# A change to a kernel

A Trainium2 kernel in raw Bass. Each change is traced through the code before it is run; then its result is given, and at the end why.

## The inputs

From the reference program:

~~~python
D_MODEL = 1024
BATCH = 1
SEQ = 256
DEPTH = 2
GRID_W = 64
CTX_LEN = 256
N_MIXERS = 2
N_A_LAYERS = (DEPTH + 1) // 2
N_B_LAYERS = DEPTH // 2
D_FF = 2816
N_MOD = 9
EPS = 1e-6
ROPE_BASE = 10000.0
Q_BLOCK = 128
NEG_INF = -1e30
A_HEADS = 8
A_HEAD_DIM = 64
A_V_DIM = 2 * A_HEAD_DIM
A_QKV_COLS = 3 * A_HEADS * A_V_DIM
A_WIDTH = A_HEADS * A_V_DIM
B_Q_HEADS = 16
B_KV_HEADS = 4
B_HEAD_DIM = 64
B_GROUP = B_Q_HEADS // B_KV_HEADS
B_QKV_COLS = (B_Q_HEADS + 2 * B_KV_HEADS) * B_HEAD_DIM
B_WIDTH = B_Q_HEADS * B_HEAD_DIM
WINDOW = 128
BAND_BLOCK = 128
HEAD_DIM = 64
NORM_EPS = 1e-6
RWKV_HEADS = 8
RWKV_WIDTH = RWKV_HEADS * HEAD_DIM
RWKV_DECAY_RANK = 64
RWKV_ICLR_RANK = 64
RWKV_GATE_RANK = 128
RWKV_GN_EPS = 64e-5
NSA_Q_HEADS = 8
NSA_KV_GROUPS = 2
NSA_CMP_LEN = 32
NSA_CMP_STRIDE = 16
NSA_CMP_HIDDEN = 256
NSA_SEL_BLOCK = 64
NSA_SEL_TOPN = 16
NSA_WINDOW = 512
NSA_FORCE_SCORE = 1e9
SWA_Q_HEADS = 8
SWA_KV_HEADS = 2
SWA_WINDOW = 128
REL_BUCKETS = 32
PEER_HEADS = 8
def setup_inputs(seed=0):
    out = dict(first_inputs(seed))
    for name, value in second_inputs(seed + 1).items():
        if name != "x":
            out[name + "_2"] = value
    return out
def setup_inputs(seed=0):
    import zlib
    import numpy as np
    out = dict(_drawn_inputs(seed))
    spreads = {}
    factors = {'b_q_gain': 6.371,
     'b_k_gain': 6.087,
     'b_sink': 8.0,
     'ln2_w_2': 3.203,
     'lnf_w_2': 2.844,
     'rwkv_k_k_2': 4.841,
     'rwkv_ln_w_2': 4.67,
     'rwkv_ln_b_2': 4.17,
     'nsa_pe_k_2': 7.796,
     'swa_sinks_2': 7.122}
    for name, (base, spread) in spreads.items():
        noise = np.random.default_rng([zlib.crc32(name.encode()), seed]).standard_normal(out[name].shape)
        drawn = base * np.exp(spread * noise) if base else spread * noise
        out[name] = __import__('jax').numpy.asarray(drawn.astype(out[name].dtype))
    for name, factor in factors.items():
        out[name] = (out[name] * factor).astype(out[name].dtype)
    return out
~~~

## The kernel

This version passes the check below. Parts that the changes do not touch are left out, as marked.

~~~python
import math
from contextlib import ExitStack
import numpy as np
import concourse.bass as bass
from concourse import mybir
P = 128
F32 = mybir.dt.float32
F32R = mybir.dt.float32r
U32 = mybir.dt.uint32
I32 = mybir.dt.int32
ALU = mybir.AluOpType
ACT = mybir.ActivationFunctionType
AX = mybir.AxisListType.X
D = 1024
DC = D // P
LAT, CTX = 256, 256
TOK = LAT + CTX
FF = 2816
# ... lines 19 to 21 left out
HD = 64
SCALE = HD ** -0.5
NEG = -1e30
A_HEADS = 8
LAM_INIT = 0.8 - 0.6 * math.exp(0.0)
B_HEADS, B_KV = 16, 4
# ... lines 28 to 37 left out
QT = LAT // P
W_TILE = 16
W_SLOTS = 3
GROUP = W_TILE // 2
SPLITS = 4
# ... lines 43 to 47 left out
IN = dict(rw=0, nq=1792, nkc=2304, nvc=2432, nks=2560, nvs=2688, nkw=2816, nvw=2944, ngate=3072,
          sq=3096, sk=3608, sv=3736, gates=3864)
MIX_ORDER = (12, 13, 4, 5, 6, 7, 0, 1, 2, 3, 8, 9, 10, 11)
AFTER_MIX = {6: "rwkv_wa", 0: "rwkv_g2"}
def ABREAST_OF(which, layer):
# ... lines 53 to 58 stand in the diff
        if len(plan) % W_TILE + width > W_TILE:
# ... lines 60 to 86 left out
    def square(name, layer, cols, rows=D, abreast=1):
        for k in range(rows // P):
            for c in cols[:abreast]:
                add(name, layer, k * P, c)
        for c in cols[abreast:]:
            for k in range(rows // P):
# ... lines 93 to 104 stand in the diff
    ffn("pre", 1)
    align()
    square("b_w_qkv", 0, B_COLS, abreast=2)
# ... lines 108 to 148 left out
PLAN = weight_plan()
# ... lines 150 to 154 left out
ADA_BLOCKS = NMOD * DC
# ... lines 156 to 164 left out
    at, out = 0, {}
# ... lines 166 to 190 left out
        at, w = CONST_AT[name]
# ... lines 192 to 198 left out
    rot = np.zeros((P, P))
# ... lines 200 to 235 left out
    for n, last in enumerate((256, 128)):
# ... lines 237 to 241 left out
    def __init__(self, sem, unit=1):
        self.sem, self.unit, self.seen = sem, unit, {}
    def due(self, eng, n=1):
        self.seen[id(eng)] = self.seen.get(id(eng), 0) + n
        return self.unit * self.seen[id(eng)]
class Ring:
    def __init__(self, full, free, bufs):
        self.full, self.free, self.bufs = full, free, bufs
        self.claimed, self.taken = 0, 0
    def given_back(self, n=1):
        return max(self.claimed + n - len(self.bufs), 0)
    def filled(self, n=1):
        return self.taken + n
    def coming(self):
        return self.bufs[self.claimed % len(self.bufs)]
    def claim(self):
        self.claimed += 1
        return self.bufs[(self.claimed - 1) % len(self.bufs)]
    def take(self):
        self.taken += 1
        return self.bufs[(self.taken - 1) % len(self.bufs)]
def model_kernel(nc, wstream, adastream, adafirst, cond, cond_cols, vecs, consts, onehots, tokens, peer_uv, out):
    ctx = ExitStack()
    with ctx:
        def sem(name):
            return ctx.enter_context(nc.semaphore(name))
        def sb(name, shape, dt=F32):
            return ctx.enter_context(nc.sbuf_tensor(name, shape, dt))
        def signal(name, unit=1):
            return Signal(sem(name), unit)
        def ring(name, bufs):
            return Ring(sem(name + "_full"), sem(name + "_free"), bufs)
        xT = sb("xT", [P, DC, TOK])
        hT = sb("hT", [P, DC, TOK])
        wt = sb("wt", [P, W_SLOTS, W_TILE * P])
        ada_t = sb("ada_t", [P, 2, D])
# ... lines 278 to 281 left out
        rstd = sb("rstd", [P, TOK])
        small = sb("small", [P, 64])
        mini = sb("mini", [P, 784])
# ... lines 285 to 298 left out
        ps = ctx.enter_context(nc.psum_tensor("ps", [P, 8, 512], F32))
        def const(name, i=0, w=None):
            at, width = CONST_AT[name]
            w = w or width
            return cst[:, at + i * w:at + (i + 1) * w]
        def v(name, i=0, w=1):
            at = VEC_AT[name][0] + i
            return vec[:, at:at + w]
        ident, ones, bones = const("ident"), const("ones"), const("bones")
        eps = const("eps")
        class Carve:
            def __init__(self, at=0):
                self.at = at
# ... lines 312 to 349 left out
        D_ = ring("psd", [ps[:, i, :] for i in range(4)])
        A_ = ring("psa", [ps[:, 4 + i, :] for i in range(4)])
# ... lines 352 to 357 left out
            def __init__(self, eng, chain):
                self.eng, self.chain, self.n = eng, chain, 0
            def __call__(self, ins):
                self.reached(self.mark(ins))
            def mark(self, ins):
                self.n += 1
                ins.then_inc(self.chain, 1)
                return self.n
            def reached(self, n):
                self.eng.wait_ge(self.chain, n)
        IN_ROWS = (3, 4, 5)
        class Weights:
            def __init__(self, pe):
                self.pe, self.at, self.owed, self.tile, self.used = pe, 0, 0, None, 0
# ... lines 372 to 402 left out
            def close(self):
                if self.tile is not None:
                    self.pe.drain()
                    self.pe.sem_inc(w_free, self.owed + 1)
                    self.owed, self.tile = 0, None
# ... lines 408 to 420 left out
        def pe_project(pe, W, mm, name, l, cols, T, ring_of, src, parts_ready=False):
# ... lines 422 to 439 left out
        def act_part(act, k, T, square=square_of):
            act.wait_ge(res_ready.sem, res_ready.due(act))
            act.activation(square(k, T), xT[:, k, 0:T], ACT.Square).then_inc(part_ready.sem, 1)
        def dve_part(dve, step, k, T, square=square_of, summed=SUMMED):
# ... lines 444 to 456 left out
        def pe_parts(pe, mm, T, idle=0, square=square_of, summed=SUMMED):
# ... lines 458 to 476 left out
        def act_rsqrt(act, step, out_, in_, scale, bias):
            step(act.activation(out_, in_, ACT.Ln, bias=bias, scale=scale))
            step(act.activation(out_, out_, ACT.Exp, scale=-0.5))
# ... lines 480 to 500 left out
        def dve_residual(dve, step, m, l, which, T, last, nxt=None, square=square_of, summed=SUMMED):
# ... lines 502 to 519 left out
        SPLIT_END = 2 * DC * TOK + 2 * SPLITS * GROUP * P
# ... lines 521 to 532 left out
        h_hi_ready = signal("h_hi_ready")
        raw_ready = signal("raw_ready")
# ... lines 535 to 541 left out
            def __init__(self, act, groups, begun=0, ahead=SPLITS):
                self.act, self.left = act, list(groups)[begun:]
                for _ in range(ahead - begun):
                    self.ahead()
            def ahead(self):
                if self.left:
                    g = self.left.pop(0)
                    n = NTH[g // 2]
                    self.act.wait_ge(w_full[n % W_SLOTS], 16 * (n // W_SLOTS + 1))
                    self.act.wait_ge(split_ring.free, split_ring.given_back())
                    hi, _ = split_ring.claim()
                    self.act.activation(hi, raw_group(g), ACT.Copy).then_inc(w_hi_ready.sem, 1)
        split_done = [0]
        class SplitLo:
            def __init__(self, dve, step, groups, begun=0, ahead=SPLITS):
                self.dve, self.step, self.left = dve, step, list(groups)[begun:]
                for _ in range(ahead - begun):
                    self.ahead()
# ... lines 560 to 573 left out
            def __init__(self, pe, W):
                self.pe, self.W, self.group, self.owed = pe, W, None, 0
# ... lines 576 to 589 left out
            def mm(self, o, pairs, start, stop, inc):
                for i, (a, b) in enumerate(pairs):
                    ins = self.pe.matmul(o, a, b, start=start and i == 0, stop=stop and i == len(pairs) - 1)
                if inc is not None:
                    ins.then_inc(inc, 1)
                elif self.owed and not start:
                    ins.then_inc(split_ring.free, 1)
                    self.owed -= 1
            def close(self):
                self.pe.drain()
                self.pe.sem_inc(split_ring.free, self.owed + 1)
# ... lines 601 to 603 left out
        def three(a, b):
            return (a[0], b[0]), (a[0], b[1]), (a[1], b[0])
        def h_parts(k, t0, t1):
            return h_hi[:, k, t0:t1], h_lo[:, k, t0:t1]
        def pe_by_chunk(pe, SW, columns, T, key, before=lambda k: None, amid=lambda k: None, behind=lambda k: None):
# ... lines 609 to 630 left out
        def pe_split_project(pe, SW, name, cols, T, r, abreast=0, before=lambda k: None):
# ... lines 632 to 750 left out
        def act_split_norm(act, groups, l, sub, T, abreast=False):
# ... lines 752 to 762 left out
        def dve_split_norm(dve, step, groups, l, sub, T, abreast=False):
# ... lines 764 to 788 left out
        def pe_ffn(pe, W, mm, which, l, T, idle=0, first=False):
            SW = SplitWeights(pe, W)
# ... lines 791 to 829 left out
        def act_ffn(act, step, which, l, sub, T, following, first=False):
# ... lines 831 to 864 left out
        def dve_ffn(dve, step, which, l, sub, T, following, ada=(), nxt=None, first=False):
# ... lines 866 to 885 left out
            for g in range(2 * ABREAST, 2 * HALF_GROUPS):
# ... lines 887 to 892 left out
                for m in added_at(g):
# ... lines 894 to 911 stand in the diff
            pe.wait_ge(A_.free, A_.given_back())
            mm(A_.claim()[:, 0:T], bones, sq[:, 0:T]).then_inc(A_.full, 1)
        def pe_rot(pe, mm):
            pe.wait_ge(qn_ring.full, qn_ring.filled())
            qn = qn_ring.take()
            pe.wait_ge(D_.free, D_.given_back())
            mm(D_.claim()[:, 0:LAT], const("rot"), qn).then_inc(D_.full, 1)
        def act_squared(act, step, T):
# ... lines 920 to 923 left out
            raw, sq = raw_ring.claim(), sqh_ring.claim()
# ... lines 925 to 937 left out
        def dve_normed(dve, step, out_, gain, T):
# ... lines 939 to 941 left out
            raw, r, qn = raw_ring.take(), rs_ring.take(), qn_ring.claim()
# ... lines 943 to 949 left out
            step(dve.tensor_tensor(out_[:, 0:LAT], qn, const("cos"), ALU.mult))
            dve.sem_inc(qn_ring.full, 1)
        def dve_turned(dve, step, out_):
            dve.wait_ge(D_.full, D_.filled())
            bank = D_.take()
            o = out_[:, 0:LAT]
            step(dve.tensor_tensor(tmp_a[:, 0:LAT], bank[:, 0:LAT], const("sin"), ALU.mult))
# ... lines 957 to 1004 stand in the diff
            weights = dve_split_norm(dve, step, A_QKV, 0, 1, TOK)
            def values(half):
                for t in range(4):
# ... lines 1008 to 1135 stand in the diff
                    k0, k1 = keys_of(A_UNITS[i][1])
# ... lines 1137 to 1142 stand in the diff
                    dve.wait_ge(SA.raised, u + 1)
                    dve.reciprocal(rs, rs).then_inc(a_inverse, 1)
                if i >= LAG + 2:
# ... lines 1146 to 1165 stand in the diff
            SW = SplitWeights(pe, W)
            pe_split_project(pe, SW, "a_w_o", range(0, D, P), TOK, D_, 4, lambda k: pe_head_sum(pe, mm, k + 2))
            SW.close()
# ... lines 1169 to 1189 stand in the diff
                if m:
# ... lines 1191 to 1193 left out
        def dve_a_out(dve, step):
            weights = SplitLo(dve, step, with_next(groups_of("a_w_o", 0, D), ffn_groups("post", 0)), ahead=1)
            for h in range(A_HEADS + 1):
                if h < A_HEADS:
                    dve.wait_ge(rso_ring.full, rso_ring.filled())
# ... lines 1199 to 1201 left out
                    dve.sem_inc(rso_ring.free, 1)
# ... lines 1203 to 1228 left out
        B_PAIRS = [(u, q) for u in range(B_HEADS // 2) for q in range(QT)]
        KV_COLS = 256 // P
        B_OUTS = [(kB[:, i], v("b_k_gain"), TOK) for i in range(KV_COLS)] + [(qB[:, i], b_gain, LAT) for i in range(8)]
        DOUBLED_AT = (4, 5)
        def pe_b_qkv(pe, W, mm):
            SW = SplitWeights(pe, W)
            n = len(B_OUTS)
            def values(ks):
                for k in ks:
                    w = SW.next("b_w_qkv", 0, k * P, D + 256, width=2)
                    for t in range(4):
                        SW.mm(banks[t][:, 0:256], three(h_parts(k, t * P, (t + 1) * P), w), k == 0, k == DC - 1,
                              D_.full if k == DC - 1 else None)
# ... lines 1242 to 1962 left out
            def values(banks, c, width, ks, full, weights=W.next):
                for k in ks:
                    w = weights("w_in", l, k * P, c, width=width)
                    for t in range(2):
                        mm(banks[t][:, 0:width * P], hT[:, k, t * P:(t + 1) * P], w, k == 0, k == DC - 1,
                           full if k == DC - 1 else None)
# ... lines 1969 to 2140 left out
        def bias_of(base, u, q):
            return biasT[:, base + 2 * u:base + 2 * u + 2, P * (1 - q):2 * P]
        def blocks_of(kind, q):
# ... lines 2144 to 2150 stand in the diff
            place = [0, None]
# ... lines 2152 to 2162 left out
            for i in range(n + LAG + 1):
# ... lines 2164 to 2187 left out
                if i > LAG:
                    w = i - LAG - 1
                    kind, u, q = N_PAIRS[w]
                    values, cmp = values_in[kind], kind == "nsa"
                    f = slice((u // 2) * HD, (u // 2 + 1) * HD)
                    t = n_turned[w % 3]
                    pe.wait_ge(SN.kept, base + w + 1)
                    if w:
                        pe.wait_ge(SN.stored, base + w)
# ... lines 2197 to 2201 left out
                    for b, (j, k) in enumerate(blocks):
                        last = b == len(blocks) - 1
                        for x in range(2):
                            mm(n_values[x * HD:(x + 1) * HD, 0:P], values[j][:, k, f], t[:, x, b, :], not cmp and b == 0,
                               last, SN.valued if last and x else None)
# ... lines 2207 to 2213 stand in the diff
                    kind, _, q = N_PAIRS[w]
                    nb = len(blocks_of(kind, q))
                    act.wait_ge(SN.turned, base + w + 1)
                    act.activation(n_turned[w % 3][:, :, 0:nb, :],
                                   ps[:, 4:6, 0:nb * P].rearrange("p x (a b) -> p x a b", b=P),
                                   ACT.Copy).then_inc(SN.kept, 1)
                if i < n and i % 2:
                    act.wait_ge(F_.full, F_.filled())
                    act.activation(gate_a[:, i // 2, :], F_.take()[:, 0:LAT], ACT.Copy).then_inc(F_.free, 1)
                if i < n:
                    kind, u, q = N_PAIRS[i]
                    parts = PARTS[kind]
                    nk = (q + 1) * P
                    s, e, st = n_scores[i % 3], n_probs[i % 3], st2[:, i % 8]
                    act.wait_ge(SN.peaked, base + i + 1)
                    for x in range(2):
                        for j in range(parts):
                            c = x * parts + j
                            ins = act.activation(e[:, x, j, 0:nk], s[:, x, j, 0:nk], ACT.Exp, bias=st[:, 0, c:c + 1],
                                                 accum_out=st[:, 1, c:c + 1])
                    if kind == "swa":
                        ins = act.activation(st[:, 2, 0:2], st[:, 2, 0:2], ACT.Exp)
                    ins.then_inc(SN.raised, 1)
        def dve_rel(dve, step, l):
            bases, outs = dict(nsa=0, swa=8), dict(nsa=ob, swa=oc)
# ... lines 2239 to 2245 stand in the diff
                    kw, uw, qw = N_PAIRS[w]
                    dve.wait_ge(SN.valued, base + w + 1)
                    dve.tensor_copy(outs[kw][:, uw, qw * P:(qw + 1) * P], n_values[:, 0:P]).then_inc(SN.stored, 1)
                if i < n:
                    kind, u, q = N_PAIRS[i]
                    parts = PARTS[kind]
                    nk = (q + 1) * P
                    s, st = n_scores[i % 3], st2[:, i % 8]
                    dve.wait_ge(SN.scored, base + i + 1)
                    if kind == "nsa":
                        b = n_banks[i % 2].rearrange("p x (j k) -> p x j k", j=2)[:, :, :, 0:nk]
                        bias = bias_of(bases[kind], u, q).unsqueeze(2).to_broadcast([P, 2, 2, nk])
# ... lines 2258 to 2304 left out
        def pe_merge(pe, W, mm, l):
            SW = SplitWeights(pe, W)
# ... lines 2307 to 2530 left out
        E_.at = 12 * P * DC
# ... lines 2532 to 2645 left out
        def act_peer_query(act, step, w=LAT):
# ... lines 2647 to 2809 left out
        def dve_peer(dve, step, l, base):
# ... lines 2811 to 2814 left out
            for i, (t, h) in enumerate(HEADS):
# ... lines 2816 to 2833 left out
                if (t, h) == (1, 1):
                    dve_peer_out(dve, step, 0, base + SLOTS)
            dve_peer_out(dve, step, 1, base + N_SLOTS)
        block = ctx.enter_context(nc.Block())
# ... lines 2838 to 2844 stand in the diff
        def _(pe):
            W = Weights(pe)
            mm = make_mm(pe, W)
            def b_out():
                pe_bias(pe, mm)
                SW = SplitWeights(pe, W)
                pe.wait_ge(D_.free, D_.given_back())
                keep_on(pe, D_.coming(), 4)
                pe_split_project(pe, SW, "b_w_o", range(0, D, P), LAT, D_, 4)
                SW.close()
                pe_parts(pe, mm, LAT, 4, b_square, DC // 2)
# ... lines 2856 to 2863 stand in the diff
                lambda: pe_b_qkv(pe, W, mm),
# ... lines 2865 to 2887 left out
        def _(act):
            step = Stepper(act, act_chain)
            def b_out():
# ... lines 2891 to 2905 left out
                scaled(DC - 2)
# ... lines 2907 to 2914 stand in the diff
                lambda: act_b_qkv(act, step),
# ... lines 2916 to 2936 left out
        def _(dve):
            step = Stepper(dve, dve_chain)
            def b_out():
                dve_bias(dve, step)
                weights = SplitLo(dve, step, with_next(groups_of("b_w_o", 0, D), ffn_groups("post", 1)), ahead=1)
                for k in range(DC):
                    dve.wait_ge(h_hi_ready.sem, h_hi_ready.due(dve))
# ... lines 2944 to 2947 left out
                for m in range(DC):
                    weights.ahead()
# ... lines 2950 to 2957 stand in the diff
                lambda: dve_b_qkv(dve, step),
# ... lines 2959 to 2979 left out
        def _(pool):
            step = Stepper(pool, pool_chain)
# ... lines 2982 to 2989 stand in the diff
                    pool_b_attend(pool)
# ... lines 2991 to 2997 left out
# ... lines 2998 to 3003 stand in the diff
# ... lines 3004 to 3009 left out
        def _(sp):
            sp.dma_start(cst[:, 0:N_FIRST], consts[:, 0:N_FIRST]).then_inc(ones_loaded, 16)
            sp.dma_start(mini[:, 4 * P:6 * P], cond_cols).then_inc(cols_loaded, 16)
# ... lines 3013 to 3069 left out
        at, w = VEC_AT[name]
# ... lines 3071 to 3105 left out
    first = by_row[:, :, :2].transpose(3, 1, 0, 2, 4).reshape(DC, P, DC * 2 * P)
# ... lines 3107 to 3130 left out
~~~

## The check

Each version is built for the chip and then run in the instruction-level simulator with its race detector on. The run must end, and the outputs must be finite and agree with the reference within bounds. A version can fail by a data race, a semaphore race, a deadlock, NaN or inf, wrong values, a read of memory that it has not written, or a refusal by the build. The simulator fills memory that was never written with NaN and refuses most reads of bytes that still belong to an earlier tile.

## Change 1, to the kernel above

~~~diff
--- before.py
+++ after.py
@@ -53,6 +53,7 @@
     columns = [(half, j) for j in range(ABREAST) for half in range(2)]
     return columns[:-1] if (which, layer) == ("pre", 0) else columns
 B_COLS = [D, D + P, *range(0, D, P)]
+A_COLS = [at for h in range(A_HEADS) for at in (h * P, D + h * P)]
 def weight_plan():
     plan = []
     def add(name, layer, row, col, width=1):
@@ -93,12 +94,11 @@
                 add(name, layer, k * P, c)
     ffn("pre", 0)
     align()
-    square("a_w_qkv", 0, range(0, 2 * D - P, P), abreast=2)
     for half in range(2):
-        if half:
-            square("a_w_qkv", 0, [2 * D - P])
+        square("a_w_qkv", 0, A_COLS[2 * half:2 * half + 2], abreast=2 * (1 - half))
         for k in range(DC):
             add("a_w_qkv", 0, k * P, 2 * D + half * 512, 4)
+    square("a_w_qkv", 0, A_COLS[4:])
     align()
     square("a_w_o", 0, range(0, D, P), abreast=4)
     ffn("post", 0)
@@ -894,18 +894,20 @@
                     dve_residual(dve, step, m, l, sub, T, g >= HALF_GROUPS, nxt)
                 dve_ada(dve, step, ada[g])
         M = Carve(SPLIT_END)
-        qT, kT = M(8, TOK), M(8, TOK)
         vA = M(4, D)
-        oT = hT
+        oT = M(8, TOK)
+        qk = [M(2, TOK) for _ in range(2)]
+        a_probs = [M(2, TOK) for _ in range(2)] + [ada_t[:, i, :].rearrange("p (c k) -> p c k", c=2) for i in range(2)]
+        turned = [a.rearrange("p (a b) -> p a b", b=P) for a in (rstd[:, :], mini[:, 0:TOK])]
+        nmax, rsum = (mini[:, TOK + 16 * i:TOK + 16 * (i + 1)].rearrange("p (a b) -> p a b", b=2) for i in range(2))
         raw_ring = ring("raw", [hT[:, i, :] for i in (0, 1)])
         sqh_ring = ring("sqh", [hT[:, i, :] for i in (2, 3)])
         rs_ring = ring("rs", [hT[:, i, :] for i in (4, 5)])
         qn_ring = ring("qn", [hT[:, 6, i * LAT:(i + 1) * LAT] for i in range(2)])
         a_gain = small[:, 9:10]
         tmp_a, tmp_b = hT[:, 7, 0:LAT], hT[:, 7, LAT:TOK]
-        O_ = Carve(SPLIT_END)
-        sqo_ring = ring("sqo", [O_(TOK) for _ in range(2)])
-        rso_ring = ring("rso", [O_(TOK) for _ in range(2)])
+        sqo_ring = ring("sqo", [hT[:, i, :] for i in (0, 1)])
+        rso_ring = ring("rso", [hT[:, i, :] for i in (2, 3)])
         def pe_sum(pe, mm, T):
             pe.wait_ge(sqh_ring.full, sqh_ring.filled())
             sq = sqh_ring.take()
@@ -957,48 +959,228 @@
             dve.sem_inc(qn_ring.free, 1)
             dve.sem_inc(D_.free, 1)
             step(dve.tensor_tensor(o, o, tmp_a[:, 0:LAT], ALU.add))
-        A_COLS = 2 * D // P
-        A_OUTS = [(qT[:, i], a_gain) for i in range(8)] + [(kT[:, i], v("a_k_gain")) for i in range(8)]
-        def pe_a_qkv(pe, W, mm):
+        lam_sum, lam_exp = signal("lam_sum"), signal("lam_exp")
+        def act_lambda(act, step):
+            act.wait_ge(lam_sum.sem, lam_sum.due(act))
+            step(act.activation(small[:, 4:6], small[:, 2:4], ACT.Exp))
+            act.sem_inc(lam_exp.sem, 1)
+        N_COLS = len(A_COLS)
+        FIRST_COLS = 4
+        class Columns:
+            def __init__(self):
+                self.projected, self.squared, self.summed, self.rooted, self.normed, self.rotated, self.ready = (
+                    sem(f"col_{k}") for k in
+                    ("projected", "squared", "summed", "rooted", "normed", "rotated", "ready"))
+        QK = Columns()
+        raws, squares, roots = ([hT[:, 2 * n + i, :] for i in range(2)] for n in range(3))
+        qns = [hT[:, 6, i * LAT:(i + 1) * LAT] for i in range(2)]
+        col_banks = [ps[:, 6], ps[:, 7]]
+        rot_bank = ps[:, 5, LAT:2 * LAT]
+        def col_out(c):
+            return qk[c // 2 % 2][:, c % 2, :]
+        def pe_col_sum(pe, mm, c):
+            pe.wait_ge(QK.squared, c + 1)
+            mm(col_banks[c % 2], bones, squares[c % 2]).then_inc(QK.summed, 1)
+        def pe_col_rot(pe, mm, c):
+            pe.wait_ge(QK.normed, c + 1)
+            if c:
+                pe.wait_ge(QK.ready, c)
+            mm(rot_bank, const("rot"), qns[c % 2]).then_inc(QK.rotated, 1)
+        def act_col_squared(act, c):
+            act.wait_ge(QK.projected, c + 1)
+            if c >= 2:
+                act.wait_ge(QK.normed, c - 1)
+            act.activation(raws[c % 2], col_banks[c % 2], ACT.Copy)
+            act.activation(squares[c % 2], col_banks[c % 2], ACT.Square).then_inc(QK.squared, 1)
+        def act_col_root(act, step, c):
+            act.wait_ge(QK.summed, c + 1)
+            r = roots[c % 2]
+            step(act.activation(r, col_banks[c % 2], ACT.Ln, bias=eps, scale=1.0 / HD))
+            act.activation(r, r, ACT.Exp, scale=-0.5).then_inc(QK.rooted, 1)
+        def dve_col_normed(dve, step, c):
+            gain = v("a_k_gain") if c % 2 else a_gain
+            raw, r, qn, o = raws[c % 2], roots[c % 2], qns[c % 2], col_out(c)
+            dve.wait_ge(QK.rooted, c + 1)
+            made = step.mark(dve.scalar_tensor_tensor(out=qn, in0=raw[:, 0:LAT], scalar=gain, in1=r[:, 0:LAT],
+                                                      op0=ALU.mult, op1=ALU.mult))
+            dve.scalar_tensor_tensor(out=o[:, LAT:TOK], in0=raw[:, LAT:TOK], scalar=gain, in1=r[:, LAT:TOK],
+                                     op0=ALU.mult, op1=ALU.mult).then_inc(QK.normed, 1)
+            step.reached(made)
+            step(dve.tensor_tensor(o[:, 0:LAT], qn, const("cos"), ALU.mult))
+        def dve_col_turned(dve, step, c):
+            o = col_out(c)[:, 0:LAT]
+            dve.wait_ge(QK.rotated, c + 1)
+            step(dve.tensor_tensor(tmp_a, rot_bank, const("sin"), ALU.mult))
+            dve.tensor_tensor(o, o, tmp_a, ALU.add).then_inc(QK.ready, 1)
+        A_UNITS = [(h, q) for h in range(A_HEADS) for q in range(4)]
+        LAG = 3
+        COLS_OVER = 2 * (N_COLS - FIRST_COLS)
+        def column_at(i, behind):
+            c, odd = divmod(i - behind, 2)
+            return FIRST_COLS + c if not odd and 0 <= c < N_COLS - FIRST_COLS else None
+        a_banks = [ps[:, 0:2], ps[:, 2:4]]
+        turn_bank = ps[:, 4]
+        a_values = [ps[:, 5, i * P:(i + 1) * P] for i in range(2)]
+        turn_banks = [ps[:, 4], ps[:, 5]]
+        value_banks = [ps[:, 6], ps[:, 7]]
+        head_ring = ring("head_sum", col_banks)
+        class Attention:
+            def __init__(self, name):
+                self.scored, self.peaked, self.raised, self.even, self.turned, self.kept, self.valued, self.stored = (
+                    sem(f"{name}_{k}") for k in
+                    ("scored", "peaked", "raised", "even", "turned", "kept", "valued", "stored"))
+        SA, SB = Attention("a"), Attention("b")
+        SN = SB
+        def keys_of(q):
+            return (0, TOK) if q < QT else (LAT, TOK)
+        def pe_a(pe, W, mm):
             SW = SplitWeights(pe, W)
-            def values(half, ks, banks):
+            n = len(A_UNITS)
+            def chunks(c, ks):
+                bank = col_banks[c % 2]
+                if ks[0] == 0:
+                    pe.wait_ge(QK.rooted, c - 1)
                 for k in ks:
+                    SW.mm(bank, three(SW.next("a_w_qkv", 0, k * P, A_COLS[c]), h_parts(k, 0, TOK)), k == 0, k == DC - 1,
+                          QK.projected if k == DC - 1 else None)
+            def values(half, first):
+                pe.wait_ge(D_.free, D_.given_back(4))
+                banks = [D_.claim() for _ in range(4)]
+                for k in range(DC):
+                    if k in (1, 2):
+                        pe_col_sum(pe, mm, first + k - 1)
+                    if k in (4, 5):
+                        pe_col_rot(pe, mm, first + k - 4)
                     w = SW.next("a_w_qkv", 0, k * P, 2 * D + half * 512, width=4)
                     for t in range(4):
                         SW.mm(banks[t], three(h_parts(k, t * P, (t + 1) * P), w), k == 0, k == DC - 1,
                               D_.full if k == DC - 1 else None)
-            def four_banks():
-                pe.wait_ge(D_.free, D_.given_back(4))
-                return [D_.claim() for _ in range(4)]
-            pe_split_project(pe, SW, "a_w_qkv", [0, P], TOK, A_, 2)
-            pe_sum(pe, mm, TOK)
-            for i in range(2, A_COLS - 1):
-                pe_split_project(pe, SW, "a_w_qkv", [i * P], TOK, A_)
-                pe_sum(pe, mm, TOK)
-                pe_rot(pe, mm)
-            values(0, range(DC), four_banks())
-            pe_split_project(pe, SW, "a_w_qkv", [(A_COLS - 1) * P], TOK, A_)
-            pe_rot(pe, mm)
-            pe_sum(pe, mm, TOK)
-            banks = four_banks()
-            values(1, range(1), banks)
-            pe_sum(pe, mm, TOK)
-            values(1, range(1, DC), banks)
-            pe_rot(pe, mm)
-            pe_rot(pe, mm)
-            SW.close()
-        def act_a_qkv(act, step):
+            both = ring_of_columns
+            pe_by_chunk(pe, SW, [(A_COLS[c], both, col_banks[c]) for c in range(2)], TOK,
+                        lambda k, c: ("a_w_qkv", 0, k * P, c))
+            values(0, 0)
+            for c in (2, 3):
+                chunks(c, range(DC))
+            values(1, 2)
+            pe.wait_ge(D_.free, D_.claimed)
+            for i in range(n + LAG + 1):
+                if i < n:
+                    h, q = A_UNITS[i]
+                    k0, k1 = keys_of(q)
+                    if q == 0:
+                        pe.wait_ge(QK.ready, 2 * (h + 1))
+                    if i >= 2:
+                        pe.wait_ge(SA.raised, i - 1)
+                    s = a_banks[i % 2]
+                    for c in range(2):
+                        r = slice(c * HD, (c + 1) * HD)
+                        mm(s[:, c, 0:k1 - k0], qk[h % 2][r, 0, q * P:(q + 1) * P], qk[h % 2][r, 1, k0:k1],
+                           inc=SA.scored if c else None)
+                if i < COLS_OVER:
+                    chunks(FIRST_COLS + i // 2, range(i % 2 * 4, i % 2 * 4 + 2))
+                if LAG <= i < n + LAG:
+                    u = i - LAG
+                    k0, k1 = keys_of(A_UNITS[u][1])
+                    a = a_probs[u % 4][:, 0, :]
+                    pe.wait_ge(SA.even, u + 1)
+                    if u:
+                        pe.wait_ge(SA.kept, u)
+                    for j in range((k1 - k0) // P):
+                        ins = pe.transpose(turn_bank[:, j * P:(j + 1) * P], a[:, j * P:(j + 1) * P], ident)
+                    ins.then_inc(SA.turned, 1)
+                if column_at(i, 5) is not None:
+                    pe_col_rot(pe, mm, column_at(i, 5))
+                if i < COLS_OVER:
+                    chunks(FIRST_COLS + i // 2, range(i % 2 * 4 + 2, i % 2 * 4 + 4))
+                if i > LAG:
+                    u = i - LAG - 1
+                    h, q = A_UNITS[u]
+                    k0, k1 = keys_of(q)
+                    t, o = turned[u % 2], a_values[u % 2]
+                    pe.wait_ge(SA.kept, u + 1)
+                    if u >= 2:
+                        pe.wait_ge(SA.stored, u - 1)
+                    nk = (k1 - k0) // P
+                    for j in range(nk):
+                        mm(o, vA[:, k0 // P + j, h * P:(h + 1) * P], t[:, j, :], j == 0, j == nk - 1,
+                           SA.valued if j == nk - 1 else None)
+                if column_at(i, 2) is not None:
+                    pe_col_sum(pe, mm, column_at(i, 2))
+                if i == COLS_OVER:
+                    SW.close()
+                if i == n - 2:
+                    pe.wait_ge(QK.rooted, N_COLS)
+                if n - 1 <= i < n + 1:
+                    pe_head_sum(pe, mm, i - (n - 1))
+            pe.wait_ge(SA.stored, n)
+        ring_of_columns = Ring(QK.projected, None, col_banks)
+        def pe_head_sum(pe, mm, h):
+            if h < A_HEADS:
+                pe.wait_ge(head_ring.free, head_ring.given_back())
+                pe.wait_ge(sqo_ring.full, sqo_ring.filled())
+                mm(head_ring.claim(), ones, sqo_ring.take()).then_inc(head_ring.full, 1)
+        def act_head_square(act, step, h):
+            act.wait_ge(sqo_ring.free, sqo_ring.given_back())
+            sq = sqo_ring.claim()
+            step(act.activation(sq, oT[:, h, :], ACT.Square))
+            act.sem_inc(sqo_ring.full, 1)
+        def act_head_root(act, step, h):
+            act.wait_ge(head_ring.full, head_ring.filled())
+            act.wait_ge(rso_ring.free, rso_ring.given_back())
+            bank, r = head_ring.take(), rso_ring.claim()
+            act_rsqrt(act, step, r, bank, 1.0 / P, eps)
+            act.sem_inc(sqo_ring.free, 1)
+            act.sem_inc(head_ring.free, 1)
+            act.sem_inc(rso_ring.full, 1)
+        def act_a(act, step):
             weights = act_split_norm(act, A_QKV, 0, 1, TOK)
-            for i in range(A_COLS):
-                act_squared(act, step, TOK)
-                if i:
-                    act_root(act, step, TOK)
-                for _ in range(1 if i < A_COLS - 2 else 5 if i == A_COLS - 2 else 0):
+            act_col_squared(act, 0)
+            act_col_squared(act, 1)
+            act_lambda(act, step)
+            weights.ahead()
+            act_col_root(act, step, 0)
+            weights.ahead()
+            act_col_root(act, step, 1)
+            for _ in range(4):
+                weights.ahead()
+            for c in (2, 3):
+                act_col_squared(act, c)
+                weights.ahead()
+            for c in (2, 3):
+                act_col_root(act, step, c)
+            for _ in range(3):
+                weights.ahead()
+            n = len(A_UNITS)
+            for i in range(n + LAG):
+                if column_at(i, 2) is not None:
+                    act_col_squared(act, column_at(i, 2))
+                if column_at(i, 3) is not None:
+                    act_col_root(act, step, column_at(i, 3))
+                if i >= LAG:
+                    u = i - LAG
+                    k0, k1 = keys_of(A_UNITS[u][1])
+                    w = k1 - k0
+                    act.wait_ge(SA.turned, u + 1)
+                    act.activation(turned[u % 2][:, 0:w // P, :],
+                                   turn_bank[:, 0:w].rearrange("p (a b) -> p a b", b=P), ACT.Copy).then_inc(SA.kept, 1)
+                if i < n:
+                    k0, k1 = keys_of(A_UNITS[i][1])
+                    w = k1 - k0
+                    act.wait_ge(SA.peaked, i + 1)
+                    for c in range(2):
+                        ins = act.activation(a_probs[i % 4][:, c, 0:w], a_banks[i % 2][:, c, 0:w], ACT.Exp,
+                                             bias=nmax[:, i % 8, c:c + 1], accum_out=rsum[:, i % 8, c:c + 1])
+                    ins.then_inc(SA.raised, 1)
+                if i % 2:
                     weights.ahead()
-            act_root(act, step, TOK)
-            weights.ahead()
+                if n - 2 <= i < n:
+                    h = i - (n - 2)
+                    act.wait_ge(SA.stored, A_UNITS.index((h, 3)) + 1)
+                    act_head_square(act, step, h)
+                if n <= i < n + 2:
+                    act_head_root(act, step, i - n)
             assert not weights.left
-        def dve_a_qkv(dve, step):
+        def dve_a(dve, step):
             dve.wait_ge(cst_loaded, 16)
             step(dve.tensor_scalar(a_gain, v("a_q_gain"), SCALE, None, ALU.mult))
             step(dve.tensor_scalar(small[:, 1:2], v("a_subln"), 1.0 - LAM_INIT, None, ALU.mult))
@@ -1008,128 +1190,33 @@
                     dve.wait_ge(D_.full, D_.filled())
                     bank = D_.take()
                     dve.tensor_copy(vA[:, t, half * 512:(half + 1) * 512], bank).then_inc(D_.free, 1)
-            last = A_COLS - 1
-            for i in range(last - 1):
-                weights.ahead()
-                dve_normed(dve, step, *A_OUTS[i], TOK)
-                if i:
-                    dve_turned(dve, step, A_OUTS[i - 1][0])
-            for _ in range(4):
-                weights.ahead()
-            values(0)
-            weights.ahead()
-            dve_turned(dve, step, A_OUTS[last - 2][0])
-            dve_normed(dve, step, *A_OUTS[last - 1], TOK)
-            dve_normed(dve, step, *A_OUTS[last], TOK)
-            weights.ahead()
-            values(1)
-            dve_turned(dve, step, A_OUTS[last - 1][0])
-            dve_turned(dve, step, A_OUTS[last][0])
-            assert not weights.left
             prod = tmp_b[:, 0:2 * HD]
             lam4 = v("lambda", 0, 4 * HD).rearrange("p (a b d) -> p a b d", a=2, b=2)
             step(dve.tensor_tensor(prod.rearrange("p (a d) -> p a d", a=2), lam4[:, :, 0, :], lam4[:, :, 1, :], ALU.mult))
             step(dve.tensor_reduce(small[:, 2:4], prod.rearrange("p (a d) -> p a d", a=2), AX, ALU.add))
             dve.sem_inc(lam_sum.sem, 1)
+            weights.ahead()
+            dve_col_normed(dve, step, 0)
+            weights.ahead()
+            dve_col_normed(dve, step, 1)
             dve.wait_ge(lam_exp.sem, lam_exp.due(dve))
             step(dve.tensor_scalar(small[:, 0:1], small[:, 5:6], small[:, 4:5], -LAM_INIT, ALU.subtract, ALU.add))
-        lam_sum, lam_exp = signal("lam_sum"), signal("lam_exp")
-        def act_lambda(act, step):
-            act.wait_ge(lam_sum.sem, lam_sum.due(act))
-            step(act.activation(small[:, 4:6], small[:, 2:4], ACT.Exp))
-            act.sem_inc(lam_exp.sem, 1)
-        A_UNITS = [(h, q) for q in range(4) for h in range(A_HEADS)]
-        LAG = 3
-        U = Carve()
-        a_probs = [U(2, TOK) for _ in range(3)]
-        a_mixed = [U(TOK) for _ in range(3)]
-        turned = [U(4, P) for _ in range(4)]
-        nmax = U(8, 2)
-        rsum = U(8, 2)
-        assert U.at <= SPLIT_END
-        a_banks = [ps[:, 0:2], ps[:, 2:4]]
-        turn_banks = [ps[:, 4], ps[:, 5]]
-        value_banks = [ps[:, 6], ps[:, 7]]
-        class Attention:
-            def __init__(self, name):
-                self.scored, self.peaked, self.raised, self.even, self.turned, self.kept, self.valued, self.stored = (
-                    sem(f"{name}_{k}") for k in
-                    ("scored", "peaked", "raised", "even", "turned", "kept", "valued", "stored"))
-        SA, SB, SN = Attention("a"), Attention("b"), Attention("n")
-        def keys_of(q):
-            return (0, TOK) if q < QT else (LAT, TOK)
-        def pe_a_attend(pe, W, mm):
-            n = len(A_UNITS)
-            for i in range(n + LAG + 1):
-                if i < n:
-                    h, q = A_UNITS[i]
-                    k0, k1 = keys_of(q)
-                    if i >= 2:
-                        pe.wait_ge(SA.raised, i - 1)
-                    s = a_banks[i % 2]
-                    for c in range(2):
-                        r = slice(c * HD, (c + 1) * HD)
-                        mm(s[:, c, 0:k1 - k0], qT[r, h, q * P:(q + 1) * P], kT[r, h, k0:k1],
-                           inc=SA.scored if c else None)
-                if LAG <= i < n + LAG:
-                    u = i - LAG
-                    k0, k1 = keys_of(A_UNITS[u][1])
-                    a, t = a_mixed[u % 3], turn_banks[u % 2]
-                    pe.wait_ge(SA.even, u + 1)
-                    for j in range((k1 - k0) // P):
-                        ins = pe.transpose(t[:, j * P:(j + 1) * P], a[:, j * P:(j + 1) * P], ident)
-                    ins.then_inc(SA.turned, 1)
-                if i > LAG:
-                    u = i - LAG - 1
-                    h, q = A_UNITS[u]
-                    k0, k1 = keys_of(q)
-                    t, o = turned[u % 4], value_banks[u % 2]
-                    pe.wait_ge(SA.kept, u + 1)
-                    if u >= 2:
-                        pe.wait_ge(SA.stored, u - 1)
-                    nk = (k1 - k0) // P
-                    for j in range(nk):
-                        mm(o[:, 0:P], vA[:, k0 // P + j, h * P:(h + 1) * P], t[:, j, :], j == 0, j == nk - 1,
-                           SA.valued if j == nk - 1 else None)
-                if i >= n + LAG - 1:
-                    pe_head_sum(pe, mm, i - (n + LAG - 1))
-            pe.wait_ge(SA.stored, n)
-        def pe_head_sum(pe, mm, h):
-            if h < A_HEADS:
-                pe.wait_ge(A_.free, A_.given_back())
-                pe.wait_ge(sqo_ring.full, sqo_ring.filled())
-                bank = A_.claim()
-                assert h >= 2 or bank is A_.bufs[h]
-                mm(bank, ones, sqo_ring.take()).then_inc(A_.full, 1)
-        def act_head_square(act, step, h):
-            act.wait_ge(sqo_ring.free, sqo_ring.given_back())
-            sq = sqo_ring.claim()
-            step(act.activation(sq, oT[:, h, :], ACT.Square))
-            act.sem_inc(sqo_ring.full, 1)
-        def act_a_attend(act, step):
-            n = len(A_UNITS)
-            for i in range(n + LAG):
-                if i >= LAG:
-                    u = i - LAG
-                    k0, k1 = keys_of(A_UNITS[u][1])
-                    w = k1 - k0
-                    act.wait_ge(SA.turned, u + 1)
-                    act.activation(turned[u % 4][:, 0:w // P, :],
-                                   turn_banks[u % 2][:, 0:w].rearrange("p (a b) -> p a b", b=P),
-                                   ACT.Copy).then_inc(SA.kept, 1)
-                if i < n:
-                    k0, k1 = keys_of(A_UNITS[i][1])
-                    w = k1 - k0
-                    act.wait_ge(SA.peaked, i + 1)
-                    for c in range(2):
-                        ins = act.activation(a_probs[i % 3][:, c, 0:w], a_banks[i % 2][:, c, 0:w], ACT.Exp,
-                                             bias=nmax[:, i % 8, c:c + 1], accum_out=rsum[:, i % 8, c:c + 1])
-                    ins.then_inc(SA.raised, 1)
-                if n <= i < n + 2:
-                    h = i - n
-                    act.wait_ge(SA.stored, A_UNITS.index((h, 3)) + 1)
-                    act_head_square(act, step, h)
-        def dve_a_attend(dve, step):
+            weights.ahead()
+            dve_col_turned(dve, step, 0)
+            dve_col_turned(dve, step, 1)
+            for _ in range(2):
+                weights.ahead()
+            values(0)
+            for _ in range(3):
+                weights.ahead()
+            for c in (2, 3):
+                dve_col_normed(dve, step, c)
+            weights.ahead()
+            for c in (2, 3):
+                dve_col_turned(dve, step, c)
+            for _ in range(2):
+                weights.ahead()
+            values(1)
             n = len(A_UNITS)
             for i in range(n + LAG + 2):
                 if i < n:
@@ -1137,6 +1224,8 @@
                     dve.wait_ge(SA.scored, i + 1)
                     dve.tensor_reduce(nmax[:, i % 8, :], a_banks[i % 2][:, :, 0:k1 - k0], AX, ALU.max,
                                       negate=True).then_inc(SA.peaked, 1)
+                if column_at(i, 4) is not None:
+                    dve_col_normed(dve, step, column_at(i, 4))
                 if 1 <= i < n + 1:
                     u = i - 1
                     rs = rsum[:, u % 8, :]
@@ -1146,20 +1235,25 @@
                     x = i - LAG - 2
                     h, q = A_UNITS[x]
                     dve.wait_ge(SA.valued, x + 1)
-                    dve.tensor_copy(oT[:, h, q * P:(q + 1) * P], value_banks[x % 2][:, 0:P]).then_inc(SA.stored, 1)
+                    dve.tensor_copy(oT[:, h, q * P:(q + 1) * P], a_values[x % 2]).then_inc(SA.stored, 1)
                 if 2 <= i < n + 2:
                     u = i - 2
                     k0, k1 = keys_of(A_UNITS[u][1])
                     w = k1 - k0
-                    p, a, rs = a_probs[u % 3], a_mixed[u % 3], rsum[:, u % 8, :]
+                    p, rs = a_probs[u % 4], rsum[:, u % 8, :]
                     dve.wait_ge(a_scaled, u + 1)
-                    dve.scalar_tensor_tensor(out=a[:, 0:w], in0=p[:, 0, 0:w], scalar=rs[:, 0:1], in1=p[:, 1, 0:w],
+                    dve.scalar_tensor_tensor(out=p[:, 0, 0:w], in0=p[:, 0, 0:w], scalar=rs[:, 0:1], in1=p[:, 1, 0:w],
                                              op0=ALU.mult, op1=ALU.add).then_inc(SA.even, 1)
+                if column_at(i, 5) is not None:
+                    dve_col_turned(dve, step, column_at(i, 5))
+                if i % 2:
+                    weights.ahead()
+            assert not weights.left
         a_inverse, a_scaled = sem("a_inverse"), sem("a_scaled")
-        def pool_a_attend(pool):
+        def pool_a(pool):
             for u, (h, q) in enumerate(A_UNITS):
                 k0, k1 = keys_of(q)
-                p, rs = a_probs[u % 3][:, 1, 0:k1 - k0], rsum[:, u % 8, :]
+                p, rs = a_probs[u % 4][:, 1, 0:k1 - k0], rsum[:, u % 8, :]
                 pool.wait_ge(a_inverse, u + 1)
                 pool.tensor_scalar(p, p, rs[:, 1:2], small[:, 0:1], ALU.mult, ALU.mult).then_inc(a_scaled, 1)
         def pe_a_out(pe, W, mm):
@@ -1169,21 +1263,16 @@
             pe_parts(pe, mm, TOK, 4)
         def act_a_out(act, step):
             weights = SplitHi(act, with_next(groups_of("a_w_o", 0, D), ffn_groups("post", 0)), ahead=1)
-            for h in range(A_HEADS + 1):
-                if h < A_HEADS:
-                    act.wait_ge(A_.full, A_.filled())
-                    act.wait_ge(rso_ring.free, rso_ring.given_back())
-                    bank, r = A_.take(), rso_ring.claim()
-                    act_rsqrt(act, step, r, bank, 1.0 / P, eps)
-                    act.sem_inc(sqo_ring.free, 1)
-                    act.sem_inc(A_.free, 1)
-                    act.sem_inc(rso_ring.full, 1)
+            for h in (2, 3):
+                act_head_square(act, step, h)
+            for h in range(A_HEADS):
+                act.wait_ge(raw_ready.sem, raw_ready.due(act))
+                act.activation(h_hi[:, h, :], oT[:, h, :], ACT.Copy).then_inc(h_hi_ready.sem, 1)
                 if h + 2 < A_HEADS:
-                    act_head_square(act, step, h + 2)
-                if h >= 1:
-                    act.wait_ge(raw_ready.sem, raw_ready.due(act))
-                    act.activation(h_hi[:, h - 1, :], oT[:, h - 1, :], ACT.Copy).then_inc(h_hi_ready.sem, 1)
-                if h in (1, 3, 5):
+                    act_head_root(act, step, h + 2)
+                if h + 4 < A_HEADS:
+                    act_head_square(act, step, h + 4)
+                if h in (0, 2, 4):
                     weights.ahead()
             for m in range(DC):
                 weights.ahead()
@@ -2144,7 +2233,7 @@
             return [(j, k) for j in range(PARTS[kind]) for k in range(q + 1)]
         def pe_rel(pe, W, mm, l):
             n = len(N_PAIRS)
-            base = l * n
+            base = len(B_PAIRS) + l * n
             queries = dict(nsa=fN, swa=fS)
             keys_in = dict(nsa=[dup[:, 2], dup[:, 3]], swa=[dupS])
             values_in = dict(nsa=[vsw[:, :, 0, :], vsw[:, :, 1, :]], swa=[vS])
@@ -2207,7 +2296,7 @@
             assert place[0] == A_STEPS
         def act_rel(act, l):
             n = len(N_PAIRS)
-            base = l * n
+            base = len(B_PAIRS) + l * n
             for i in range(n + LAG):
                 if i >= LAG:
                     w = i - LAG
@@ -2239,7 +2328,7 @@
             step(dve.tensor_scalar(swa_neg, v("swa_sink", l * 8, 8), -1.0, None, ALU.mult))
             dve.wait_ge(bias_loaded.sem, 16 * (l + 1))
             n = len(N_PAIRS)
-            base = l * n
+            base = len(B_PAIRS) + l * n
             for i in range(n + LAG + 2):
                 if i >= LAG + 2:
                     w = i - LAG - 2
@@ -2838,7 +2927,7 @@
         GATHER_STAGE = 17
         SPLIT_STAGES = (1, 3, 4, 5, 6, 8, 9, 16, 24)
         N_STAGES = 10 + 2 * 8 + 1
-        RUN_ON = (0, 2, 3, 4, 16, 24, 12, 13, 20, 21)
+        RUN_ON = (0, 1, 2, 3, 4, 16, 24, 12, 13, 20, 21)
         phases_before = [sum(n not in RUN_ON for n in range(m)) for m in range(N_STAGES)]
         out_done = signal("out_done", 16)
         @block.tensor
@@ -2856,8 +2945,8 @@
             pe.wait_ge(ones_loaded, 16)
             stages = [
                 lambda: pe_ffn(pe, W, mm, "pre", 0, TOK, 4, True),
-                lambda: pe_a_qkv(pe, W, mm),
-                lambda: pe_a_attend(pe, W, mm),
+                lambda: pe_a(pe, W, mm),
+                lambda: None,
                 lambda: pe_a_out(pe, W, mm),
                 lambda: pe_ffn(pe, W, mm, "post", 0, TOK, 4),
                 lambda: pe_ffn(pe, W, mm, "pre", 1, TOK, 4),
@@ -2907,8 +2996,8 @@
                 act_parts(act, step, LAT)
             stages = [
                 lambda: act_ffn(act, step, "pre", 0, 0, TOK, A_QKV, True),
-                lambda: (act_a_qkv(act, step), act_lambda(act, step)),
-                lambda: act_a_attend(act, step),
+                lambda: act_a(act, step),
+                lambda: None,
                 lambda: act_a_out(act, step),
                 lambda: act_ffn(act, step, "post", 0, 2, TOK, ffn_groups("pre", 1)),
                 lambda: act_ffn(act, step, "pre", 1, 0, TOK, B_QKV),
@@ -2950,8 +3039,8 @@
                     dve_residual(dve, step, m, 1, 1, LAT, True, None, b_square, DC // 2)
             stages = [
                 lambda: dve_ffn(dve, step, "pre", 0, 0, TOK, A_QKV, ADA_PRE0, (0, 1), True),
-                lambda: dve_a_qkv(dve, step),
-                lambda: dve_a_attend(dve, step),
+                lambda: dve_a(dve, step),
+                lambda: None,
                 lambda: dve_a_out(dve, step),
                 lambda: dve_ffn(dve, step, "post", 0, 2, TOK, ffn_groups("pre", 1), ADA_POST0, (1, 0)),
                 lambda: dve_ffn(dve, step, "pre", 1, 0, TOK, B_QKV, ADA_PRE1, (1, 1)),
@@ -2982,8 +3071,8 @@
             pool.wait_ge(strip_loaded[(DC - 1) % STRIP_BUFS], 16 * ((DC - 1) // STRIP_BUFS + 1))
             pool.dma_start(silu_cc[:, :, :], cond).then_inc(cond_loaded, 16)
             for n in range(N_STAGES):
-                if n == 2:
-                    pool_a_attend(pool)
+                if n == 1:
+                    pool_a(pool)
                 if n == 6:
                     pool.dma_start(oh_sb, onehots).then_inc(oh_loaded.sem, 16)
                 if n == 7:
@@ -2998,6 +3087,7 @@
                 if n == 0:
                     pool_ada(pool, ADA_PRE0)
                 if n == 4:
+                    pool.wait_ge(SA.stored, len(A_UNITS))
                     pool_ada(pool, ADA_POST0)
                 if n == 5:
                     pool_ada(pool, ADA_PRE1)
~~~

### Trace

1. The diff, hunk by hunk.
- `A_COLS` interleaves q and k columns per head; `weight_plan` reorders the a_w_qkv blocks to match.
- Carving: `vA`, `oT`, `qk`, two `a_probs` in M; two more `a_probs` on `ada_t`; `turned` on `rstd` and `mini`; `nmax`/`rsum` on `mini`; sqo/rso rings on `hT` 0 to 3.
- New column pipeline: semaphores `QK.*`, `col_banks` = PSUM banks 6 and 7, `rot_bank` = bank 5 columns 256:512.
- Attention: `a_banks` = banks 0 to 3, `turn_bank` = bank 4, `a_values` = bank 5 columns 0:128 and 128:256. `SN = SB`.
- `pe_a`, `act_a`, `dve_a`, `pool_a` merge projection and attention; `act_a_out` is reordered; head sums use `head_ring`.
- `pe_rel`, `act_rel`, `dve_rel` add 16 to `base`; stage 1 joins `RUN_ON`; Pool waits `SA.stored` before ADA_POST0.

2. Does the stream match its consumption? The plan gives 16 blocks for columns 0 and 1 abreast, 32 for values half 0, 16 for columns 2 and 3 (`abreast=0`, column-major), 32 for half 1, and 96 for columns 4 to 15. That is 192 blocks, 12 tiles, 24 groups, with no width-4 block crossing a tile. `pe_a` takes them in that order.

3. Do the four split slots starve? Group 4 on ACT needs the free of group 0, which is signalled inside group 1. Group 5 needs that of group 1, signalled at k=1 of `values(0, 0)`, after `pe_col_sum(0)`, whose `squared` is already out. DVE's group 6 needs free 2, signalled at k=2, before the rotation at k=4 which needs only `normed` 1. Groups 7 to 14 follow the same pattern. In the loop, group 12 runs at i=0 and 1 and frees group 11, which ACT uses for group 15 at i=1. ACT has 11 + 17 further calls and DVE 11 + 18, so nothing is left over.

4. Can the loop wait in a circle? At trip i, PE needs `even` i-2 and `kept` i-3 from trip i-1 of DVE and ACT, `squared` from the start of ACT trip i, and `stored` i-5 from DVE trip i-1. DVE's `dve_col_turned` at trip i needs the rotation of PE trip i. Head 2 needs `ready` 6 at i=8; column 5 is turned at DVE trip 7. No circle appears.

5. Are the two `qk` slots overwritten early? Column 4 goes to `qk[0]` at DVE i=4, after `dve.wait_ge(SA.scored, i + 1)` = 5, so head 0's units 0 to 3 have been read. Column 6 at i=8 follows `scored` 9. This closes for every head, since column 2h starts at i=4(h-1).

6. Buffers. `a_probs[i % 4]` is rewritten by ACT at trip i after `turned` i-2, so the transpose of unit i-4 is over. `turned[u % 2]` is rewritten after the transposes of u, which follow the values of u-2 on PE. `raws` are guarded by `normed` c-1, and `qns` by `rotated` inside the preceding turn. M keeps its size: 4096+4096+2048+2048 = 12288 words, against 8192+4096 before. `ada_t` is protected later by the Pool wait. `act_head_square(0)` at i=30 writes `hT` 0 after `peaked` 31, long after DVE's last raw read at trip 26. Whether `mini` 512:544 (once cond_cols) is needed later is decided in omitted lines.

7. The tail. ACT's squares of heads 2 and 3 have no direct `stored` wait. ACT's last `turned` 32 follows PE's `even` 32, from DVE trip 33, after the store of unit 28; heads up to 6 end at unit 27. Head 7 is squared after a `raw_ready` from `dve_a_out`. PE waits `QK.rooted` 16 before head sums reuse banks 6 and 7. Closed.

8. `SN = SB` with base 16 is right if B attention raises each of the eight semaphores 16 times; `B_PAIRS` has 8*2 = 16 entries, and those lines are left out.

9. PSUM bank 4: PE waits `SA.kept, u` before transposing u, so ACT has finished reading. Banks 6 and 7 alternate by column, and `chunks` waits `rooted` c-1. Both close at whole-bank level.

10. PSUM bank 5 holds `a_values[0]`, `a_values[1]` and `rot_bank`. Are PE's writes ordered against DVE's reads of the whole bank? PE writes unit u after `pe.wait_ge(SA.stored, u - 1)`, which covers unit u-2 only. For u=6 at PE i=10: `stored` 5 covers units 0 to 4. DVE copies unit 5 from `a_values[1]` at its trip 10, after `valued` 6 from PE trip 9. PE's other waits at trip 10 include `raised` 9, `even` 8 (DVE trip 9) and `kept` 7; none follows that copy. So TensorE may write columns 0:128 of bank 5 while VectorE reads columns 128:256 on the same partitions. The removed code used `value_banks[u % 2]`, two separate banks.

11. The rotation adds a second pair. At i=9, `column_at(9, 5)` gives column 6: PE writes `rot_bank`, runs two chunk steps, then writes `a_values` of unit 5. DVE's `tensor_tensor(tmp_a, rot_bank, ...)` waits only for `rotated` 7, and PE waits for `QK.ready` 7 only before the next rotation. The value matmuls are unordered with that read too. The rotation of trip 9 is likewise unordered with DVE's copy of unit 4. Column ranges are disjoint, so finite values would survive an address-only view. The Trainium skill's PSUM page, however, says two engines on one bank and quadrant collide even at disjoint columns, and that guarding must be by bank. Accumulation bits are safe, as each group is contiguous on PE.

12. Deadlock, stream order and buffer reuse close. The remaining fault is bank 5, shared by PE and DVE without a bank-wide wait, from the second value unit through the last. A PSUM bank conflict is the forecast; the doubt is whether the particular schedule or the detector's granularity exposes disjoint columns.

Verdict before the run: it fails with a data race (chance of passing: 42 in 100).

### Result

The version failed with a data race.

~~~text
PsumBankConflict: PSUM bank conflict (core 0): DVE READ(ps) and the earlier PE WRITE(ps) both use PSUM bank 5, partitions 0-31, and nothing orders them: the earlier instruction is PE instruction #2087 and engine DVE is only synchronized with PE instructions through #2071.
Prior Instruction I-2401 :  PE Matmult wait:S[a_kept]>=2 out=[dt.float32@ps_set+2688:[[4096, 128], [1, 128]]] in=[dt.float32@mini_set:[[784, 128], [1, 128]], dt.float32@arena_set+16384:[[28672, 128], [1, 128]]] start_tensor_calc=True stop_tensor_calc=False tile_size=(128, 128) tile_position=(0, 0) 
Current Instruction I-30248 : DVE TensorCopy wait:S[a_valued]>=1 out=[dt.float32@arena_set+20480:[[28672, 128], [1, 128]]] in=[dt.float32@ps_set+2560:[[4096, 128], [1, 128]]]  update:S[a_stored]++1
~~~

## Trying a fix

Steps 10 and 11 found it. The message's PE matmul, offset 2688 after `a_kept` 2, is unit 1 in `a_values[1]`; DVE's copy, offset 2560 after `a_valued` 1, reads unit 0. Both lie in bank 5. The repair must order value writes and rotations against every earlier DVE read there.

~~~diff
--- before.py
+++ after.py
@@ -1090,4 +1090,5 @@
                     ins.then_inc(SA.turned, 1)
                 if column_at(i, 5) is not None:
+                    pe.wait_ge(SA.stored, i - LAG - 1)
                     pe_col_rot(pe, mm, column_at(i, 5))
                 if i < COLS_OVER:
@@ -1099,6 +1100,8 @@
                     t, o = turned[u % 2], a_values[u % 2]
                     pe.wait_ge(SA.kept, u + 1)
-                    if u >= 2:
-                        pe.wait_ge(SA.stored, u - 1)
+                    if u:
+                        pe.wait_ge(SA.stored, u)
+                    if column_at(i, 5) is not None:
+                        pe.wait_ge(QK.ready, column_at(i, 5) + 1)
                     nk = (k1 - k0) // P
                     for j in range(nk):
~~~

Each PE write to bank 5 now follows the last DVE read of it. The new risk is a circle: at PE trip i the waits need DVE trip i, which needs only `scored` i+1, `valued` i-4 and the rotation, all issued earlier. Rotations 0 to 3 are covered by `QK.ready` 4 at i=4. No space changes. A second fault, such as reuse of `mini` or a missing order in left-out lines, may still show. Chance of passing: 70 in 100.

The patched version passed the check.

The run confirms that the patched waits satisfy the detector and the value check and that no circle arises; the patched version was not run on a chip. The patch cures the fault by ordering the bank's accesses, and gives up the overlap of DVE's reads with PE's next writes there. The list after "needs only" is incomplete: DVE trip i also waits for `raised` i and `a_scaled` i-1, and on a trip that norms a column for that column's `QK.rooted`, all supplied by earlier trips. The waits inside `weights.ahead()` stand in left-out lines; for those the absence of a circle rests on the passing run. Neither hunk was tested alone.

## Why change 1 failed

The rule is that of the Trainium skill's PSUM page: two engines may not use one bank and quadrant unordered, whatever the columns. Before the change the same wait for the slot of two units ago sufficed, because value slots alternated between `ps[:, 6]` and `ps[:, 7]`.

A chip would be harmed when the accesses overlap: the page reports `PSUM_COLLISION`, status 1004 and wrong data for readers.

The trace in hindsight. Step 10 decided it. Its u=6 example recounts correctly, except that its list of PE's waits at trip 10 leaves out some, among them `QK.rooted` 8 in `chunks`, which comes from ACT trip 9 and does not follow the copy either. The message shows the first instance of the value pair, as step 12's "from the second value unit" allows. The doubt about the detector's granularity is settled: it reports by bank and partitions despite disjoint columns. Step 11's second pair, the rotation against value copies and the value matmuls against the `rot_bank` read, is real by the code but was not the reported pair; the patched version orders both. Step 8, the end of step 6 on `mini`, and parts of steps 3 and 7 rested on left-out lines; the passing run shows no fault there.

To carry over. When PSUM results that had separate banks are packed into one bank, recheck every wait by bank, for accesses that share a quadrant of 32 partitions: a wait that frees the slot of two units ago does not order PE's write against another engine's read of the neighbouring columns.
